# Two-layer hybrid forward pass with SSD, short convolution, gated recurrence and FFNs

A Trainium2 kernel in Tile, and a series of changes to it. Each change is traced through the code, then its result is given.

The kernel keeps activations transposed, with 128 features on the partitions and 1092 columns for a 1024-token prompt, a 4-column gap and a 64-token sample. `weights` loads a 128 by 1024 weight tile, splits it into float32r high and low parts, and `project` sums three partial products per k-tile into three PSUM banks of 364 columns each. `prefetch` stores split weights in `ahead` under a tuple key, and `project` pops that key or loads the tile itself. ScalarE evaluates the activations, VectorE does most of the elementwise work and the scans, GpSimd copies histories and issues many DMAs, and generators in `between` are stepped inside `product` so that SSD work runs between the matmuls. The on-chip buffers are pool tiles, and Tile derives the waits from the reads and writes of each tile.

## The inputs

The reference program's inputs, by name, type and shape:

~~~text
x_prompt: float32 [1, 1024, 1024]
x_sample: float32 [1, 64, 1024]
state_ssd_conv: float32 [1, 3, 1536]
state_ssd: float32 [1, 16, 64, 128]
state_sconv: float32 [1, 2, 1024]
state_lru_conv: float32 [1, 3, 1024]
state_lru: float32 [1, 1024]
state_ffn_conv: float32 [2, 1, 2, 2816]
norm_mix: float32 [2, 1024]
norm_ffn: float32 [2, 1024]
norm_final: float32 [1024]
ab_w_in: float32 [1024, 5648]
ssd_conv_w: float32 [4, 1536]
ssd_conv_b: float32 [1536]
ssd_dt_bias: float32 [16]
ssd_a_log: float32 [16]
ssd_d: float32 [16]
ssd_norm: float32 [1024]
sc_conv_w: float32 [3, 1024]
sc_conv_b: float32 [1024]
ab_w_out: float32 [2048, 1024]
lru_w_in: float32 [1024, 2048]
lru_conv_w: float32 [4, 1024]
lru_conv_b: float32 [1024]
lru_wa: float32 [4, 256, 256]
lru_ba: float32 [4, 256]
lru_wx: float32 [4, 256, 256]
lru_bx: float32 [4, 256]
lru_lambda: float32 [1024]
lru_w_out: float32 [1024, 1024]
ffn_w_in: float32 [2, 1024, 5632]
ffn_conv_w: float32 [2, 3, 2816]
ffn_conv_b: float32 [2, 2816]
ffn_w_out: float32 [2, 2816, 1024]
~~~

## The kernel

This version passes the check below.

~~~python
import numpy as np
import concourse.bacc as bacc
import concourse.bass as bass
import concourse.tile as tile
from concourse import mybir
from concourse.bass_utils import run_bass_kernel_spmd
F = mybir.dt.float32
R = mybir.dt.float32r
AF = mybir.ActivationFunctionType
OP = mybir.AluOpType
P = 128
D = 1024
KT = D // P
L = 1024
LS = 64
PAD = 4
S0 = L + PAD
T = S0 + LS
NB = 3
BL = T // NB
NCH = L // P
H = 16
FT = 22
EPS = 1e-6
CONVS = {"ssd": (12, 4), "sc": (8, 3), "lru": (8, 4), "ffn0": (FT, 3), "ffn1": (FT, 3)}
def columns():
    at, n = {}, 0
    for k in ("mix0", "mix1", "fn0", "fn1", "fin", "ssdn"):
        at[k] = n
        n += KT
    for k, (c, w) in CONVS.items():
        at[k + "_w"], at[k + "_b"], at[k + "_h"] = n, n + c * w, n + c * (w + 1)
        n += c * (2 * w)
    for k, c in (("ba", 8), ("bx", 8), ("lam", 8), ("st", 8), ("dsk", 8), ("dtb", 1), ("alog", 1)):
        at[k] = n
        n += c
    return at, n
AT, NPAR = columns()
def b3(t):
    return t[:, 0:T].rearrange("p (b n) -> p b n", b=NB)
def program(nc, tc, a, ctx):
    V, S, G, TE = nc.vector, nc.scalar, nc.gpsimd, nc.tensor
    const = ctx.enter_context(tc.tile_pool(name="const", bufs=1))
    sl = ctx.enter_context(tc.tile_pool(name="sl", bufs=1))
    wp = ctx.enter_context(tc.tile_pool(name="wp", bufs=1))
    sm = ctx.enter_context(tc.tile_pool(name="sm", bufs=1))
    pm = ctx.enter_context(tc.tile_pool(name="pm", bufs=2, space=bass.MemoryType.PSUM))
    pa = ctx.enter_context(tc.tile_pool(name="pa", bufs=2, space=bass.MemoryType.PSUM))
    dram = ctx.enter_context(tc.tile_pool(name="dram", bufs=1, space=bass.MemoryType.DRAM))
    n_of = {}
    def slot(tag, bufs, dt=F, cols=T):
        n_of[tag] = n_of.get(tag, 0) + 1
        return sl.tile([P, cols], dt, tag=tag, bufs=bufs, name=f"{tag}{n_of[tag]}")
    def xg(dt=R):
        return slot("xg", 16, dt)
    def xr(dt=F, cols=T):
        return slot("xr", 8, dt, cols)
    def ring(dt=F, cols=T):
        return slot("ring", 8, dt, cols)
    def wk(cols=T):
        return slot("wk", 5, F, cols)
    def conv_buffer():
        return slot("wk", 5, F, T + PAD)
    def small(shape, tag, bufs=1, dt=F):
        n_of[tag] = n_of.get(tag, 0) + 1
        return sm.tile(shape, dt, tag=tag, bufs=bufs, name=f"{tag}{n_of[tag]}")
    def psum():
        n_of["pm"] = n_of.get("pm", 0) + 1
        return pm.tile([P, NB, 512], F, tag="pm", name=f"pm{n_of['pm']}")
    def aux():
        n_of["pa"] = n_of.get("pa", 0) + 1
        return pa.tile([P, 4, P], F, tag="pa", name=f"pa{n_of['pa']}")
    def scratch(name, shape):
        return dram.tile(shape, F, name=name, tag=name)
    par = const.tile([P, NPAR], F, name="par")
    nc.scalar.dma_start(par, a["par"])
    idm = const.tile([P, 2, P], F, name="idm")
    nc.scalar.dma_start(idm, a["idm"])
    ident, tri = idm[:, 0], idm[:, 1]
    ones = const.tile([P, P], F, name="ones")
    G.memset(ones, 1.0)
    eps = const.tile([P, 1], F, name="eps")
    G.memset(eps, EPS)
    def col(key, i=0, n=1, rows=P):
        return par[0:rows, AT[key] + i:AT[key] + i + n]
    half = CONVS["ssd"][0] * (CONVS["ssd"][1] + 1)
    V.tensor_scalar_mul(col("ssd_w", 0, half), col("ssd_w", 0, half), 0.5)
    V.tensor_scalar_mul(col("ba", 0, 16), col("ba", 0, 16), 0.5)
    keep = {k: const.tile([P, n, 2, w - 1], F, name="keep_" + k) for k, (n, w) in CONVS.items()}
    keep_lru = const.tile([P, 8, 2], F, name="keep_lru")
    def weights(src):
        out = []
        for i in range(2):
            n = n_of["w"] = n_of.get("w", 0) + 1
            raw = wp.tile([P, 512], F, tag="raw", bufs=3, name=f"raw{n}")
            h = wp.tile([P, 512], R, tag="wh", bufs=6, name=f"wh{n}")
            l = wp.tile([P, 512], R, tag="wl", bufs=6, name=f"wl{n}")
            nc.sync.dma_start(raw, src[:, i * 512:(i + 1) * 512])
            S.activation(h, raw, AF.Copy)
            V.tensor_sub(l, raw, h.bitcast(F))
            out.append((h, l))
        return out
    def piece(w, j):
        at = slice(j % 4 * P, (j % 4 + 1) * P)
        return w[j // 4][0][:, at], w[j // 4][1][:, at]
    between, ticks = [], {"n": 0}
    def step():
        if between:
            try:
                next(between[0])
            except StopIteration:
                between.pop(0)
    def tick():
        ticks["n"] += 1
        if ticks["n"] % 2 == 0 or len(between) > 1:
            step()
    def rest():
        while between:
            step()
    def product(ps, terms):
        n = len(terms) * 3
        i = 0
        for (wh, wl), (xh, xl) in terms:
            for w, x in ((wh, xh), (wl, xh), (wh, xl)):
                for b in range(NB):
                    TE.matmul(ps[:, b, 0:BL], w, x[:, b * BL:(b + 1) * BL], start=i == 0, stop=i == n - 1)
                i += 1
            tick()
    ahead, split_last = {}, {}
    def prefetch(key):
        ahead[key] = weights(a[key[0]][key[1:]])
    def project(key, xs):
        if key not in ahead:
            prefetch(key)
        w = ahead.pop(key)
        ps = psum()
        product(ps, [(piece(w, k), xs[k]) for k in range(KT)])
        return ps[:, :, 0:BL]
    def split(src, make):
        h, l = make(R), make(R)
        S.activation(h, src, AF.Copy)
        V.tensor_sub(l, src, h.bitcast(F))
        return h, l
    def split_scaled(src, scale, make):
        h, l = make(R), make(R)
        S.activation(h, src, AF.Copy, scale=scale)
        split_last[0] = V.scalar_tensor_tensor(l, src, scale, h.bitcast(F), op0=OP.mult, op1=OP.subtract).ins
        return h, l
    def sum_square(ss, src, first, by=V):
        if first:
            S.activation(ss, src, AF.Square)
        else:
            sq = wk()
            S.activation(sq, src, AF.Square)
            by.tensor_add(ss, ss, sq)
    def rms(ss, width):
        v, r, out = wk(), wk(), ss
        for b in range(NB):
            at = slice(b * BL, (b + 1) * BL)
            ps = aux().rearrange("p a b -> p (a b)")[:, 0:BL]
            TE.matmul(ps, ones, ss[:, at], start=True, stop=True)
            rstd(ps, v[:, at], r[:, at], out[:, at], width)
        return out
    def rstd(sums, v, r, out, width):
        S.activation(r, sums, AF.Abs_reciprocal_sqrt, bias=eps, scale=1.0 / width)
        V.tensor_scalar(v, sums, 1.0 / width, EPS, op0=OP.mult, op1=OP.add)
        S.activation(out, r, AF.Square)
        V.scalar_tensor_tensor(out, out, -0.5, v, op0=OP.mult, op1=OP.mult)
        V.scalar_tensor_tensor(out, out, 1.5, r, op0=OP.add, op1=OP.mult)
    def history(cb, kind, i):
        n = CONVS[kind][1] - 1
        G.memset(cb[:, 0:PAD], 0.0)
        G.tensor_copy(cb[:, PAD + S0 - n:PAD + S0], col(kind + "_h", i * n, n))
    def conv(cb, kind, i, out):
        w = CONVS[kind][1]
        history(cb, kind, i)
        G.tensor_copy(keep[kind][:, i, 0], cb[:, PAD + L - w + 1:PAD + L])
        G.tensor_copy(keep[kind][:, i, 1], cb[:, PAD + T - w + 1:PAD + T])
        at = PAD - w + 1
        S.activation(out, cb[:, at:at + T], AF.Identity, bias=col(kind + "_b", i), scale=col(kind + "_w", i * w))
        for k in range(1, w):
            V.scalar_tensor_tensor(out, cb[:, at + k:at + k + T], col(kind + "_w", i * w + k), out, op0=OP.mult, op1=OP.add)
    def softplus(x, tmp1, tmp2):
        S.activation(tmp1, x, AF.Abs)
        V.tensor_scalar_min(tmp1, tmp1, 80.0)
        S.activation(tmp2, tmp1, AF.Exp, scale=-1.0)
        ln = softplus.ln
        S.activation(ln, tmp2, AF.Ln)
        V.tensor_add(tmp1, tmp1, ln)
        V.tensor_scalar(tmp1, tmp1, -1.0, 1.0, op0=OP.mult, op1=OP.add)
        V.tensor_mul(tmp2, tmp2, tmp1)
        V.tensor_scalar_add(tmp1, tmp2, 1.0)
        last = S.activation(ln, tmp1, AF.Ln).ins
        V.scalar_tensor_tensor(tmp1, tmp1, -1.0, tmp2, op0=OP.add, op1=OP.subtract)
        V.tensor_sub(ln, ln, tmp1)
        V.scalar_tensor_tensor(x, x, 0.0, ln, op0=OP.max, op1=OP.add)
        return last
    def chunk(xs, ws, XR, done=None):
        for m in range(KT):
            ps = psum()
            product(ps, [(piece(w, m), x) for w, x in zip(ws, xs)])
            V.tensor_add(b3(XR[m]), b3(XR[m]), ps[:, :, 0:BL])
            if done:
                done(m)
    class Next:
        def __init__(self, XR, key, make=None, spill=None):
            self.XR, self.key, self.xs, self.spill = XR, key, [], spill
        def __call__(self, m):
            self.xs.append(split_scaled(self.XR[m], col(self.key, m), xg))
            if self.spill is not None:
                nc.gpsimd.dma_start(self.spill[m], self.XR[m])
            if m == 0:
                self.ss = slot("ss", 2)
            sum_square(self.ss, self.XR[m], m == 0, G)
        def rs(self):
            return rms(self.ss, D)
    def chunks(n, produce, w_out, XR, done, after):
        tiles = {}
        def flush(i):
            ws = [weights(w_out[i]), weights(w_out[i + 1])]
            if i + 2 == n and after:
                prefetch(after)
            use = [tiles.pop(i), tiles.pop(i + 1)]
            if i + 2 == n and not after:
                done(use, ws)
            else:
                chunk(use, ws, XR, done if i + 2 == n else None)
        for i in range(n):
            tiles[i] = produce(i)
            if i % 2 == 0 and 2 <= i < n - 2:
                flush(i - 2)
        flush(n - 4)
        flush(n - 2)
    w_in = "ab_in"
    xin, XGs = [], []
    for k in range(KT):
        t = xr()
        nc.sync.dma_start(t, a["x"][:, k])
        xin.append(t)
        XGs.append(split_scaled(t, col("mix0", k), xg))
        if k == 0:
            prefetch((w_in, 0))
        if k == 2:
            prefetch((w_in, 6))
    ss = slot("ss", 2)
    with tc.issue_after(split_last[0]):
        for k in range(KT):
            sum_square(ss, xin[k], k == 0)
    ps_dt = project((w_in, 0), XGs)
    dt16 = ring()
    S.activation(b3(dt16)[0:H], ps_dt[0:H], AF.Copy)
    raw_z = wk()
    S.activation(b3(raw_z), project((w_in, 6), XGs), AF.Copy)
    prefetch((w_in, 8))
    RS = rms(ss, D)
    at_d = scratch("at_d", [H, T])
    al_d = scratch("al_d", [H, NCH + 1])
    t1, t2, t3, At, Mk = ring(), ring(), ring(), ring(), ring()
    r16 = slice(0, H)
    V.tensor_mul(dt16[r16], dt16[r16], RS[r16])
    V.tensor_scalar_add(dt16[r16], dt16[r16], col("dtb", rows=H))
    softplus.ln = t3[r16]
    with_dt = softplus(dt16[r16], t1[r16], t2[r16])
    an = small([H, 2], "an")
    S.activation(an[:, 0:1], col("alog", rows=H), AF.Exp)
    S.activation(an[:, 1:2], an[:, 0:1], AF.Ln)
    V.tensor_sub(an[:, 1:2], an[:, 1:2], col("alog", rows=H))
    V.tensor_scalar_add(an[:, 1:2], an[:, 1:2], -1.0)
    V.tensor_mul(an[:, 0:1], an[:, 0:1], an[:, 1:2])
    V.tensor_scalar_mul(t1[r16], dt16[r16], an[:, 0:1])
    G.memset(Mk[r16], 1.0)
    G.memset(Mk[r16, 0:L].rearrange("p (c n) -> p c n", n=P)[:, :, 0:1], 0.0)
    G.memset(Mk[r16, L:L + 1], 0.0)
    G.memset(Mk[r16, S0:S0 + 1], 0.0)
    V.tensor_tensor_scan(At[r16], Mk[r16], t1[r16], 0.0, op0=OP.mult, op1=OP.add)
    nc.gpsimd.dma_start(at_d, At[r16])
    ends = small([H, NCH + 1], "ends")
    V.tensor_copy(ends[:, 0:NCH], At[r16, 0:L].rearrange("p (c n) -> p c n", n=P)[:, :, P - 1])
    V.tensor_copy(ends[:, NCH:], At[r16, T - 1:T])
    nc.gpsimd.dma_start(al_d, ends)
    cd = small([P, H, NCH + 1], "cd")
    nc.gpsimd.dma_start(cd, al_d.partition_broadcast(P))
    at_t = small([P, NCH + 1, H], "at_t")
    dt_t = small([P, NCH + 1, H], "dt_t")
    dd_t = small([P, NCH + 1, H], "dd_t")
    def by_token():
        for _ in range(16):
            yield
        for src, dst in ((At, at_t), (dt16, dt_t)):
            pt = aux().rearrange("p a b -> p (a b)")
            G.memset(dst[LS:P, NCH], 0.0)
            for c in range(NCH):
                TE.transpose(pt[:, c * H:(c + 1) * H], src[r16, c * P:(c + 1) * P], ident[r16, r16])
            TE.transpose(pt[0:LS, NCH * H:(NCH + 1) * H], src[r16, S0:T], ident[r16, r16])
            S.activation(dst[:, 0:NCH].rearrange("p c h -> p (c h)"), pt[:, 0:NCH * H], AF.Copy)
            S.activation(dst[0:LS, NCH], pt[0:LS, NCH * H:(NCH + 1) * H], AF.Copy)
            yield
        V.tensor_sub(dd_t, cd.rearrange("p h c -> p c h"), at_t)
        V.tensor_scalar_min(dd_t, dd_t, 0.0)
        S.activation(dd_t, dd_t, AF.Exp)
        V.tensor_mul(dd_t, dd_t, dt_t)
        S.activation(cd, cd, AF.Exp)
    def silu_conv(i, ps, make):
        cb = conv_buffer()
        V.tensor_mul(b3(cb[:, PAD:]), ps, b3(RS))
        out = make()
        conv(cb, "ssd", i, out)
        S.activation(cb[:, 0:T], out, AF.Tanh)
        V.scalar_tensor_tensor(out, cb[:, 0:T], 1.0, out, op0=OP.add, op1=OP.mult)
        return out
    groups = {}
    def group_bc(g):
        bt = silu_conv(8 + g, project((w_in, 1 + 2 * g), XGs), xr)
        ct = silu_conv(10 + g, project((w_in, 2 + 2 * g), XGs), xr)
        return bt, ct
    def group_prepare(g, bt, ct):
        cb_m = xr()
        btok = xr(cols=L)
        btok_s = small([LS, P], "btok_s", 2)
        for q in range(2):
            pq, pb = aux(), aux()
            for j in range(4):
                c = slice((4 * q + j) * P, (4 * q + j + 1) * P)
                TE.matmul(pq[:, j], bt[:, c], ct[:, c], start=True, stop=True)
                TE.transpose(pb[:, j], bt[:, c], ident)
            at = slice(4 * q * P, 4 * (q + 1) * P)
            V.tensor_mul(cb_m[:, at].rearrange("p (c n) -> p c n", n=P), pq, tri[:, None, :].to_broadcast([P, 4, P]))
            S.activation(btok[:, at].rearrange("p (c n) -> p c n", n=P), pb, AF.Copy)
            yield
        pq = aux()
        TE.matmul(pq[0:LS, 0, 0:LS], bt[:, S0:T], ct[:, S0:T], start=True, stop=True)
        TE.transpose(pq[0:LS, 1], bt[:, S0:T], ident)
        V.tensor_mul(cb_m[0:LS, S0:T], pq[0:LS, 0, 0:LS], tri[0:LS, 0:LS])
        S.activation(btok_s, pq[0:LS, 1], AF.Copy)
        yield
        groups[g] = (ct, cb_m, btok, btok_s)
    yz_d = scratch("yz_d", [KT, P, T])
    ssz = {}
    def heads(i, xs, zz):
        h0 = 2 * i
        Ra, Rb, Re = ring(), ring(), ring()
        nc.gpsimd.dma_start(Ra, at_d[h0:h0 + 1, :].to_broadcast([P, T]))
        nc.gpsimd.dma_start(Rb, at_d[h0 + 1:h0 + 2, :].to_broadcast([P, T]))
        nc.gpsimd.dma_start(Re[0:64], at_d[h0:h0 + 1, :].to_broadcast([64, T]))
        nc.gpsimd.dma_start(Re[64:P], at_d[h0 + 1:h0 + 2, :].to_broadcast([64, T]))
        st = small([P, P], "st", 1)
        nc.gpsimd.dma_start(st, a["state_ssd"][:, i])
        yield
        ct, cb_m, btok, btok_s = groups[i // 4]
        def by_head(t, n, c0, rows=P):
            return t[0:rows, c0:c0 + n, h0:h0 + 2].unsqueeze(3).to_broadcast([rows, n, 2, 64])
        def four(t):
            return t.rearrange("p c (h d) -> p c h d", h=2)
        for h, Rt in ((h0, Ra), (h0 + 1, Rb)):
            for c in range(NCH):
                S.activation(Rt[:, c * P:(c + 1) * P], Rt[:, c * P:(c + 1) * P], AF.Relu, bias=at_t[:, c, h:h + 1], scale=-1.0)
            S.activation(Rt[0:LS, S0:T], Rt[0:LS, S0:T], AF.Relu, bias=at_t[0:LS, NCH, h:h + 1], scale=-1.0)
            S.activation(Rt[:, 0:L], Rt[:, 0:L], AF.Exp, scale=-1.0)
            S.activation(Rt[0:LS, S0:T], Rt[0:LS, S0:T], AF.Exp, scale=-1.0)
            V.tensor_mul(Rt[:, 0:L], Rt[:, 0:L], cb_m[:, 0:L])
            V.tensor_mul(Rt[0:LS, S0:T], Rt[0:LS, S0:T], cb_m[0:LS, S0:T])
        S.activation(Re, Re, AF.Exp)
        Xd, Xe = ring(cols=L), ring(cols=L)
        Xds, Xes = small([LS, P], "xds", 1), small([LS, P], "xes", 1)
        Xdv, Xev = Xd.rearrange("p (c n) -> p c n", n=P), Xe.rearrange("p (c n) -> p c n", n=P)
        for q in range(2):
            pt = aux()
            for j in range(4):
                TE.transpose(pt[:, j], xs[:, (4 * q + j) * P:(4 * q + j + 1) * P], ident)
            V.tensor_mul(four(Xdv[:, 4 * q:4 * q + 4]), four(pt), by_head(dt_t, 4, 4 * q))
            V.tensor_mul(four(Xev[:, 4 * q:4 * q + 4]), four(pt), by_head(dd_t, 4, 4 * q))
            yield
        pt = aux()
        TE.transpose(pt[0:LS, 0], xs[:, S0:T], ident)
        V.tensor_mul(four(Xds[:, None, :]), four(pt[0:LS, 0:1]), by_head(dt_t, 1, NCH, LS))
        V.tensor_mul(four(Xes[:, None, :]), four(pt[0:LS, 0:1]), by_head(dd_t, 1, NCH, LS))
        yield
        Hs = ring(cols=L)
        for q in range(2):
            p_s = aux()
            for j in range(4):
                c = 4 * q + j
                TE.matmul(p_s[:, j], btok[:, c * P:(c + 1) * P], Xe[:, c * P:(c + 1) * P], start=True, stop=True)
            for j in range(4):
                c = 4 * q + j
                if c == 0:
                    V.tensor_copy(Hs[:, 0:P], p_s[:, 0])
                    continue
                for k in range(2):
                    o = slice(c * P + 64 * k, c * P + 64 * k + 64)
                    before = slice((c - 1) * P + 64 * k, (c - 1) * P + 64 * k + 64)
                    V.scalar_tensor_tensor(Hs[:, o], Hs[:, before], cd[:, h0 + k, c:c + 1], p_s[:, j, 64 * k:64 * k + 64], op0=OP.mult, op1=OP.add)
            yield
        nc.gpsimd.dma_start(a["o_p_ssd"][:, i], Hs[:, L - P:L])
        p_s = aux()
        TE.matmul(p_s[:, 0], btok_s, Xes, start=True, stop=True)
        Hn = small([P, P], "hn", 1)
        for k in range(2):
            V.scalar_tensor_tensor(Hn[:, 64 * k:64 * k + 64], st[:, 64 * k:64 * k + 64], cd[:, h0 + k, NCH:], p_s[:, 0, 64 * k:64 * k + 64], op0=OP.mult, op1=OP.add)
        nc.gpsimd.dma_start(a["o_s_ssd"][:, i], Hn)
        yield
        for q in range(3):
            pd = aux()
            n = 4 if q < 2 else 1
            for j in range(n):
                c = 4 * q + j
                for k, Rt in ((0, Ra), (1, Rb)):
                    if q < 2:
                        TE.matmul(pd[64 * k:64 * k + 64, j], Xd[:, c * P + 64 * k:c * P + 64 * k + 64], Rt[:, c * P:(c + 1) * P], start=True, stop=True)
                    else:
                        TE.matmul(pd[64 * k:64 * k + 64, 0, 0:LS], Xds[:, 64 * k:64 * k + 64], Rt[0:LS, S0:T], start=True, stop=True)
            at = slice(4 * q * P, 4 * (q + 1) * P) if q < 2 else slice(S0, T)
            out = xs[:, at].rearrange("p (c n) -> p c n", c=n)
            V.scalar_tensor_tensor(out, out, col("dsk", i), pd[:, 0:n, 0:P if q < 2 else LS], op0=OP.mult, op1=OP.add)
            yield
        for q in range(3):
            po = aux()
            cs = [c for c in range(4 * q, 4 * q + 4) if 0 < c < NCH]
            for c in cs:
                TE.matmul(po[:, c % 4], Hs[:, (c - 1) * P:c * P], ct[:, c * P:(c + 1) * P], start=True, stop=True)
            if q == 2:
                TE.matmul(po[:, 0, 0:LS], st, ct[:, S0:T], start=True, stop=True)
                V.tensor_mul(Re[:, S0:T], Re[:, S0:T], po[:, 0, 0:LS])
            else:
                r = Re[:, cs[0] * P:(cs[-1] + 1) * P].rearrange("p (c n) -> p c n", n=P)
                V.tensor_mul(r, r, po[:, cs[0] % 4:cs[-1] % 4 + 1])
            yield
        V.tensor_add(xs[:, P:T], xs[:, P:T], Re[:, P:T])
        V.scalar_tensor_tensor(zz, zz, 0.5, xs, op0=OP.mult, op1=OP.mult)
        nc.gpsimd.dma_start(yz_d[i], zz)
        if not ssz:
            ssz[0] = slot("ss", 2)
            sum_square(ssz[0], zz, True)
        else:
            sum_square(ssz[0], zz, False)
    def z_tile(i):
        if i == 0:
            zz = raw_z
            V.tensor_mul(zz, zz, RS)
        else:
            zz = wk()
            V.tensor_mul(b3(zz), project((w_in, 6 + 2 * i), XGs), b3(RS))
        t = wk()
        S.activation(t, zz, AF.Tanh, scale=0.5)
        V.scalar_tensor_tensor(zz, t, 1.0, zz, op0=OP.add, op1=OP.mult)
        return zz
    ysc_d = scratch("ysc_d", [KT, P, T])
    def short_conv(i, now):
        ps = project((w_in, 21 + 3 * i), XGs)
        between.extend(now)
        t = wk()
        V.tensor_mul(b3(t), ps, b3(RS))
        V.tensor_mul(t, t, RS)
        ps = project((w_in, 22 + 3 * i), XGs)
        cb = conv_buffer()
        V.tensor_mul(b3(cb[:, PAD:]), ps, b3(t))
        conv(cb, "sc", i, t)
        V.tensor_mul(t, t, RS)
        ps = project((w_in, 23 + 3 * i), XGs)
        V.tensor_mul(b3(t), ps, b3(t))
        nc.gpsimd.dma_start(ysc_d[i], t)
    z1 = z_tile(0)
    bc = group_bc(0)
    between.extend([by_token(), group_prepare(0, *bc)])
    for i in range(8):
        zz = z1
        z1 = z_tile(i + 1) if i < 7 else None
        xs = silu_conv(i, project((w_in, 5 + 2 * i), XGs), ring)
        if i == 3:
            bc = group_bc(1)
        now = heads(i, xs, zz)
        next(now)
        short_conv(i, [group_prepare(1, *bc), now] if i == 3 else [now])
    XR, RS2 = [], {}
    for m in range(KT):
        t = xr()
        nc.gpsimd.dma_start(t, a["x"][:, m])
        XR.append(t)
    def ab_tile(i):
        y = wk()
        if i < 8:
            nc.gpsimd.dma_start(y, ysc_d[i])
        else:
            nc.gpsimd.dma_start(y, yz_d[i - 8])
            V.scalar_tensor_tensor(y, y, col("ssdn", i - 8), RS2[0], op0=OP.mult, op1=OP.mult)
        if i == 6:
            rest()
            RS2[0] = rms(ssz[0], D)
        return split(y, ring)
    def ffn(layer, XGs, rs, XR, done, after):
        kind = f"ffn{layer}"
        state = {}
        def make(f):
            ps = project(("f_in", layer, 2 * f), XGs)
            if f == 0:
                prefetch(("f_in", layer, 1))
                state["rs"] = rs()
            RS = state["rs"]
            cb = conv_buffer()
            V.tensor_mul(b3(cb[:, PAD:]), ps, b3(RS))
            g = wk()
            conv(cb, kind, f, g)
            S.activation(g, g, AF.Gelu_apprx_tanh)
            V.tensor_mul(g, g, RS)
            ps = project(("f_in", layer, 2 * f + 1), XGs)
            hh = wk()
            V.tensor_mul(b3(hh), ps, b3(g))
            return split(hh, ring)
        chunks(FT, make, a["f_out"][layer], XR, done, after)
    nxt = Next(XR, "fn0")
    chunks(16, ab_tile, a["ab_out"], XR, nxt, ("f_in", 0, 0))
    x_d = scratch("x_d", [KT, P, T])
    last, nxt = nxt, Next(XR, "mix1", spill=x_d)
    ffn(0, last.xs, last.rs, XR, nxt, ("lru_in", 8))
    XGs = nxt.xs
    sp = small([P, 8], "sp")
    u1, u2, u3 = small([P, 8], "u1"), small([P, 8], "u2"), small([P, 8], "u3")
    with tc.issue_after(split_last[0]):
        V.tensor_scalar_mul(sp, col("lam", 0, 8), -1.0)
    softplus.ln = u3
    softplus(sp, u1, u2)
    sp2, sp4 = small([P, 8], "sp2"), small([P, 8], "sp4")
    V.tensor_scalar_mul(sp2, sp, 2.0)
    V.tensor_scalar_mul(sp4, sp, -4.0)
    hs_d = scratch("hs_d", [KT, P, T])
    state = {}
    def xb_tiles(hd):
        out = []
        for j in range(2):
            i = 2 * hd + j
            ps = project(("lru_in", 8 + i), XGs)
            if i == 0:
                prefetch(("lru_in", 9))
                state["rs"] = nxt.rs()
            cb = conv_buffer()
            V.tensor_mul(b3(cb[:, PAD:]), ps, b3(state["rs"]))
            xb = xr()
            conv(cb, "lru", i, xb)
            out.append(xb)
        return out
    def gate_tiles(hd):
        out = []
        for j in range(2):
            ps = project(("lru_in", 2 * hd + j), XGs)
            g = ring()
            V.tensor_mul(b3(g), ps, b3(state["rs"]))
            S.activation(g, g, AF.Gelu_apprx_tanh)
            out.append(g)
        return out
    def gates(hd, xb, sx, nx):
        ax = weights(a["lru_ax"][hd])
        def part(o):
            ps = psum()
            product(ps, [(piece(ax, 4 * k + o), sx[k]) for k in range(2)])
            return ps[:, :, 0:BL]
        us = []
        for j in range(2):
            i = 2 * hd + j
            s, u = xr(), xr()
            S.activation(b3(s), part(j), AF.Tanh, bias=col("ba", i), scale=0.5)
            S.activation(b3(u), part(2 + j), AF.Tanh, bias=col("bx", i), scale=0.5)
            us.append((s, u))
        nsx = [split(t, ring) for t in nx] if nx else None
        gs = gate_tiles(hd)
        for j in range(2):
            i = 2 * hd + j
            s, u = us[j]
            V.scalar_tensor_tensor(u, u, 1.0, xb[j], op0=OP.add, op1=OP.mult)
            a0, q = wk(), wk()
            S.activation(a0, s, AF.Exp, bias=sp4[:, i:i + 1], scale=sp4[:, i:i + 1])
            S.activation(s, s, AF.Tanh, bias=sp2[:, i:i + 1], scale=sp2[:, i:i + 1])
            V.tensor_scalar_add(q, s, 1.0)
            V.scalar_tensor_tensor(q, a0, 1.0, q, op0=OP.add, op1=OP.mult)
            V.tensor_scalar(q, q, -0.25, 1.0, op0=OP.mult, op1=OP.add)
            V.scalar_tensor_tensor(q, a0, 1.0, q, op0=OP.add, op1=OP.mult)
            S.activation(s, s, AF.Sqrt)
            V.tensor_scalar(a0, q, 2.0, -1.0, op0=OP.mult, op1=OP.add)
            V.tensor_mul(s, s, q)
            V.tensor_mul(u, u, s)
            G.memset(a0[:, L:S0], 0.0)
            G.memset(u[:, L:S0], 0.0)
            G.tensor_copy(u[:, S0 - 1:S0], col("st", i))
            V.tensor_tensor_scan(s, a0, u, 0.0, op0=OP.mult, op1=OP.add)
            G.tensor_copy(keep_lru[:, i, 0:1], s[:, L - 1:L])
            G.tensor_copy(keep_lru[:, i, 1:2], s[:, T - 1:T])
            V.tensor_mul(gs[j], gs[j], s)
            nc.gpsimd.dma_start(hs_d[i], gs[j])
        return nsx
    xb = xb_tiles(0)
    sx = [split(t, ring) for t in xb]
    for hd in range(4):
        nx = xb_tiles(hd + 1) if hd < 3 else None
        sx = gates(hd, xb, sx, nx)
        xb = nx
    XR = []
    for m in range(KT):
        t = xr()
        nc.gpsimd.dma_start(t, x_d[m])
        XR.append(t)
    def c_tile(i):
        g = wk()
        nc.gpsimd.dma_start(g, hs_d[i])
        return split(g, ring)
    nxt = Next(XR, "fn1")
    chunks(8, c_tile, a["lru_out"], XR, nxt, ("f_in", 1, 0))
    def finish(xs, ws):
        ss = slot("ss", 2)
        RS = slot("ss", 2)
        blocks = [slice(b * BL, (b + 1) * BL) for b in range(NB)]
        sqs, ys = [xg(F) for _ in range(KT)], [xg(F) for _ in range(KT)]
        def accumulate(b, ms):
            at = blocks[b]
            ps = psum()
            for j, m in enumerate(ms):
                i = 0
                for w, (xh, xl) in zip(ws, xs):
                    wh, wl = piece(w, m)
                    for wx, x in ((wh, xh), (wl, xh), (wh, xl)):
                        TE.matmul(ps[:, j, 0:BL], wx, x[:, at], start=i == 0, stop=i == 5)
                        i += 1
            for j, m in enumerate(ms):
                V.tensor_add(XR[m][:, at], XR[m][:, at], ps[:, j, 0:BL])
                S.activation(sqs[m][:, at], XR[m][:, at], AF.Square)
                if b < NB - 1 and m:
                    G.tensor_add(ss[:, at], (ss if m > 1 else sqs[0])[:, at], sqs[m][:, at])
        def chain(b):
            at = blocks[b]
            pt = aux().rearrange("p a b -> p (a b)")[:, 0:BL]
            if b < NB - 1:
                TE.matmul(pt, ones, ss[:, at], start=True, stop=True)
            else:
                for m in range(KT):
                    TE.matmul(pt, ones, sqs[m][:, at], start=m == 0, stop=m == KT - 1)
            v, r = wk(), wk()
            rstd(pt, v[:, at], r[:, at], RS[:, at], D)
        def results(b):
            at = blocks[b]
            on_pool = (1, 4, 7) if b < NB - 1 else ()
            for m in on_pool:
                S.activation(ys[m][:, at], XR[m][:, at], AF.Copy, scale=col("fin", m))
            for m in range(KT):
                y = ys[m][:, at]
                if m in on_pool:
                    G.tensor_mul(y, y, RS[:, at])
                else:
                    V.scalar_tensor_tensor(y, XR[m][:, at], col("fin", m), RS[:, at], op0=OP.mult, op1=OP.mult)
                (nc.gpsimd if m in on_pool else nc.sync).dma_start(a["o_y"][:, m, at], y)
        thirds = (range(0, 3), range(3, 6), range(6, KT))
        for b in range(NB):
            for k, ms in enumerate(thirds):
                accumulate(b, ms)
                if b == 1 and k == 1:
                    chain(0)
        chain(1)
        results(0)
        chain(2)
        results(1)
        results(2)
    last = nxt
    ffn(1, last.xs, last.rs, XR, finish, None)
    for k in keep:
        nc.gpsimd.dma_start(a["o_keep_" + k], keep[k].rearrange("p a b c -> p (a b c)"))
    nc.gpsimd.dma_start(a["o_lru"], keep_lru.rearrange("p a b -> p (a b)"))
def tiles_of(w):
    m = w.shape[1] // P
    return np.ascontiguousarray(w.reshape(KT, P, m, P).transpose(2, 1, 0, 3).reshape(m, P, KT * P))
def by_partition(v):
    v = np.asarray(v)
    n = v.shape[-1] // P
    v = v.reshape(v.shape[:-1] + (n, P))
    return np.moveaxis(v, (-1, -2), (0, 1))
def layout(x):
    x = {k: np.asarray(v) for k, v in x.items()}
    xt = np.zeros((T, D), np.float32)
    xt[0:L] = x["x_prompt"][0]
    xt[S0:T] = x["x_sample"][0]
    out = {"x": np.ascontiguousarray(xt.T.reshape(KT, P, T).transpose(1, 0, 2))}
    par = np.zeros((P, NPAR), np.float32)
    def put(key, v):
        v = np.asarray(v).reshape(v.shape[0], -1)
        par[0:v.shape[0], AT[key]:AT[key] + v.shape[1]] = v
    for key, v in (("mix0", x["norm_mix"][0]), ("mix1", x["norm_mix"][1]), ("fn0", x["norm_ffn"][0]), ("fn1", x["norm_ffn"][1]),
                   ("fin", x["norm_final"]), ("ssdn", x["ssd_norm"])):
        put(key, by_partition(v))
    for key, w, b, st in (("ssd", x["ssd_conv_w"], x["ssd_conv_b"], x["state_ssd_conv"][0]),
                          ("sc", x["sc_conv_w"], x["sc_conv_b"], x["state_sconv"][0]),
                          ("lru", x["lru_conv_w"], x["lru_conv_b"], x["state_lru_conv"][0]),
                          ("ffn0", x["ffn_conv_w"][0], x["ffn_conv_b"][0], x["state_ffn_conv"][0, 0]),
                          ("ffn1", x["ffn_conv_w"][1], x["ffn_conv_b"][1], x["state_ffn_conv"][1, 0])):
        n, k = CONVS[key]
        put(key + "_w", by_partition(w))
        put(key + "_b", by_partition(b))
        put(key + "_h", by_partition(st))
    put("ba", by_partition(x["lru_ba"].reshape(-1)))
    put("bx", by_partition(x["lru_bx"].reshape(-1)))
    put("lam", by_partition(x["lru_lambda"]))
    put("st", by_partition(x["state_lru"][0]))
    put("dsk", by_partition(np.repeat(x["ssd_d"], 64)))
    put("dtb", x["ssd_dt_bias"][:, None])
    put("alog", x["ssd_a_log"][:, None])
    out["par"] = par
    idm = np.zeros((P, 2, P), np.float32)
    idm[:, 0] = np.eye(P)
    idm[:, 1] = np.triu(np.ones((P, P)))
    out["idm"] = idm
    out["state_ssd"] = np.ascontiguousarray(x["state_ssd"][0].transpose(2, 0, 1).reshape(P, 8, P))
    w = x["ab_w_in"]
    wdt = np.zeros((D, P), np.float32)
    wdt[:, 0:H] = w[:, 2560:2576]
    parts = [tiles_of(wdt)]
    z, xs, bb, cc = tiles_of(w[:, 0:1024]), tiles_of(w[:, 1024:2048]), tiles_of(w[:, 2048:2304]), tiles_of(w[:, 2304:2560])
    gb, gc, sh = tiles_of(w[:, 2576:3600]), tiles_of(w[:, 3600:4624]), tiles_of(w[:, 4624:5648])
    parts.append(np.stack([bb, cc], 1).reshape(4, P, 1024))
    parts.append(np.stack([xs, z], 1).reshape(16, P, 1024))
    parts.append(np.stack([gc, sh, gb], 1).reshape(24, P, 1024))
    out["ab_in"] = np.concatenate(parts)
    wo = x["ab_w_out"].reshape(16, P, D)
    out["ab_out"] = np.concatenate([wo[8:], wo[:8]])
    out["lru_in"] = tiles_of(x["lru_w_in"])
    ax = np.stack([x["lru_wa"], x["lru_wx"]], 2).reshape(4, 2, P, 512)
    out["lru_ax"] = np.ascontiguousarray(ax.transpose(0, 2, 1, 3).reshape(4, P, 1024))
    out["lru_out"] = np.ascontiguousarray(x["lru_w_out"].reshape(8, P, D))
    fi = x["ffn_w_in"]
    out["f_in"] = np.stack([np.stack([tiles_of(fi[l][:, :2816]), tiles_of(fi[l][:, 2816:])], 1).reshape(2 * FT, P, 1024) for l in range(2)])
    out["f_out"] = np.ascontiguousarray(x["ffn_w_out"].reshape(2, FT, P, D))
    return out
OUTS = {"o_y": (P, KT, T), "o_p_ssd": (P, 8, P), "o_s_ssd": (P, 8, P), "o_lru": (P, 16)}
OUTS.update({"o_keep_" + k: (P, n * 2 * (w - 1)) for k, (n, w) in CONVS.items()})
def unlayout(r):
    y = np.ascontiguousarray(r["o_y"].transpose(2, 1, 0).reshape(T, D))
    def states(name):
        s = r["o_" + name].reshape(P, 16, 64)
        return np.ascontiguousarray(s.transpose(1, 2, 0))[None]
    def kept(k):
        n, w = CONVS[k]
        t = r["o_keep_" + k].reshape(P, n, 2, w - 1)
        return np.ascontiguousarray(t.transpose(2, 3, 1, 0).reshape(2, w - 1, n * P))
    lru = np.ascontiguousarray(r["o_lru"].reshape(P, 8, 2).transpose(2, 1, 0).reshape(2, 1, D))
    kc, ks, kl, f0, f1 = (kept(k) for k in ("ssd", "sc", "lru", "ffn0", "ffn1"))
    seqs = []
    for s, ssd in ((0, states("p_ssd")), (1, states("s_ssd"))):
        seqs.append((kc[s:s + 1], ssd, ks[s:s + 1], kl[s:s + 1], lru[s], np.stack([f0[s:s + 1], f1[s:s + 1]])))
    return (y[None, 0:L], y[None, S0:T]) + seqs[0] + seqs[1]
def build(nc, arrays):
    from contextlib import ExitStack
    ap = {k: nc.dram_tensor(k, v.shape, F, kind="ExternalInput").ap() for k, v in arrays.items()}
    for k, s in OUTS.items():
        ap[k] = nc.dram_tensor(k, s, F, kind="ExternalOutput").ap()
    with tile.TileContext(nc) as tc, ExitStack() as ctx:
        program(nc, tc, ap, ctx)
def kernel(**inputs):
    arrays = layout(inputs)
    nc = bacc.Bacc("TRN2", target_bir_lowering=False, num_devices=1)
    build(nc, arrays)
    r = run_bass_kernel_spmd(nc, [arrays], core_ids=[0])
    return unlayout(r.results[0])
~~~

## The check

Each version is built for the chip and then run in the instruction-level simulator with its race detector on. The run must end, and the outputs must be finite and agree with the reference within bounds. A version can fail by a data race (a PSUM bank conflict among them), a semaphore race, a deadlock, NaN or inf, wrong values, a read of memory that it has not written, or a refusal by the build. The simulator fills memory that was never written with NaN and refuses most reads of bytes that still belong to an earlier tile. Tile gives a tile its slot at its first write; tiles of one tag take their slots in the order in which the code first writes them, while other ready work may be reordered; a deadlock over slots is found when the kernel is built.

## Change 1, to the kernel above

~~~diff
--- before.py
+++ after.py
@@ -190,11 +190,10 @@
         V.tensor_scalar(tmp1, tmp1, -1.0, 1.0, op0=OP.mult, op1=OP.add)
         V.tensor_mul(tmp2, tmp2, tmp1)
         V.tensor_scalar_add(tmp1, tmp2, 1.0)
-        last = S.activation(ln, tmp1, AF.Ln).ins
+        S.activation(ln, tmp1, AF.Ln)
         V.scalar_tensor_tensor(tmp1, tmp1, -1.0, tmp2, op0=OP.add, op1=OP.subtract)
         V.tensor_sub(ln, ln, tmp1)
         V.scalar_tensor_tensor(x, x, 0.0, ln, op0=OP.max, op1=OP.add)
-        return last
     def chunk(xs, ws, XR, done=None):
         for m in range(KT):
             ps = psum()
@@ -239,19 +238,29 @@
         xin.append(t)
         XGs.append(split_scaled(t, col("mix0", k), xg))
         if k == 0:
-            prefetch((w_in, 0))
+            raw_dt = wp.tile([P, 512], F, tag="raw", bufs=3, name="raw_dt")[:, 0:3 * H * KT].rearrange("p (k n) -> p k n", k=KT)
+            w_dt = wp.tile([P, 512], R, tag="wh", bufs=6, name="w_dt")[:, 0:3 * H * KT].rearrange("p (k n) -> p k n", k=KT)
+            nc.sync.dma_start(raw_dt, a["w_dt"])
+            S.activation(w_dt, raw_dt, AF.Copy)
+            V.tensor_sub(w_dt[:, :, 2 * H:], raw_dt[:, :, 2 * H:], w_dt[:, :, 0:H].bitcast(F))
         if k == 2:
-            prefetch((w_in, 6))
+            prefetch((w_in, 5))
     ss = slot("ss", 2)
     with tc.issue_after(split_last[0]):
         for k in range(KT):
             sum_square(ss, xin[k], k == 0)
-    ps_dt = project((w_in, 0), XGs)
+    ps = psum()
+    for k in range(KT):
+        for i in range(2):
+            for b in range(NB):
+                TE.matmul(ps[0:3 * H, b, 0:BL], w_dt[:, k], XGs[k][i][:, b * BL:(b + 1) * BL], start=k + i == 0, stop=k + i == KT)
     dt16 = ring()
-    S.activation(b3(dt16)[0:H], ps_dt[0:H], AF.Copy)
+    S.activation(b3(dt16)[0:H], ps[0:H, :, 0:BL], AF.Copy)
+    V.tensor_add(b3(dt16)[0:H], b3(dt16)[0:H], ps[32:32 + H, :, 0:BL])
     raw_z = wk()
-    S.activation(b3(raw_z), project((w_in, 6), XGs), AF.Copy)
-    prefetch((w_in, 8))
+    S.activation(b3(raw_z), project((w_in, 5), XGs), AF.Copy)
+    prefetch((w_in, 0))
+    prefetch((w_in, 1))
     RS = rms(ss, D)
     at_d = scratch("at_d", [H, T])
     al_d = scratch("al_d", [H, NCH + 1])
@@ -260,7 +269,7 @@
     V.tensor_mul(dt16[r16], dt16[r16], RS[r16])
     V.tensor_scalar_add(dt16[r16], dt16[r16], col("dtb", rows=H))
     softplus.ln = t3[r16]
-    with_dt = softplus(dt16[r16], t1[r16], t2[r16])
+    softplus(dt16[r16], t1[r16], t2[r16])
     an = small([H, 2], "an")
     S.activation(an[:, 0:1], col("alog", rows=H), AF.Exp)
     S.activation(an[:, 1:2], an[:, 0:1], AF.Ln)
@@ -310,8 +319,8 @@
         return out
     groups = {}
     def group_bc(g):
-        bt = silu_conv(8 + g, project((w_in, 1 + 2 * g), XGs), xr)
-        ct = silu_conv(10 + g, project((w_in, 2 + 2 * g), XGs), xr)
+        bt = silu_conv(8 + g, project((w_in, 2 * g), XGs), xr)
+        ct = silu_conv(10 + g, project((w_in, 1 + 2 * g), XGs), xr)
         return bt, ct
     def group_prepare(g, bt, ct):
         cb_m = xr()
@@ -439,14 +448,14 @@
             V.tensor_mul(zz, zz, RS)
         else:
             zz = wk()
-            V.tensor_mul(b3(zz), project((w_in, 6 + 2 * i), XGs), b3(RS))
+            V.tensor_mul(b3(zz), project((w_in, 5 + 2 * i), XGs), b3(RS))
         t = wk()
         S.activation(t, zz, AF.Tanh, scale=0.5)
         V.scalar_tensor_tensor(zz, t, 1.0, zz, op0=OP.add, op1=OP.mult)
         return zz
     ysc_d = scratch("ysc_d", [KT, P, T])
     def short_conv(i, now):
-        ps = project((w_in, 21 + 3 * i), XGs)
+        ps = project((w_in, 20 + 3 * i), XGs)
         between.extend(now)
         t = wk()
         V.tensor_mul(b3(t), ps, b3(RS))
@@ -456,7 +465,7 @@
         V.tensor_mul(b3(cb[:, PAD:]), ps, b3(t))
         conv(cb, "sc", i, t)
         V.tensor_mul(t, t, RS)
-        ps = project((w_in, 23 + 3 * i), XGs)
+        ps = project((w_in, 22 + 3 * i), XGs)
         V.tensor_mul(b3(t), ps, b3(t))
         nc.gpsimd.dma_start(ysc_d[i], t)
     z1 = z_tile(0)
@@ -465,7 +474,7 @@
     for i in range(8):
         zz = z1
         z1 = z_tile(i + 1) if i < 7 else None
-        xs = silu_conv(i, project((w_in, 5 + 2 * i), XGs), ring)
+        xs = silu_conv(i, project((w_in, 4 + 2 * i), XGs), ring)
         if i == 3:
             bc = group_bc(1)
         now = heads(i, xs, zz)
@@ -705,9 +714,10 @@
     out["idm"] = idm
     out["state_ssd"] = np.ascontiguousarray(x["state_ssd"][0].transpose(2, 0, 1).reshape(P, 8, P))
     w = x["ab_w_in"]
-    wdt = np.zeros((D, P), np.float32)
-    wdt[:, 0:H] = w[:, 2560:2576]
-    parts = [tiles_of(wdt)]
+    wdt = np.zeros((P, KT, 3 * H), np.float32)
+    wdt[:, :, 0:H] = wdt[:, :, 2 * H:] = w[:, 2560:2576].reshape(KT, P, H).transpose(1, 0, 2)
+    out["w_dt"] = wdt
+    parts = []
     z, xs, bb, cc = tiles_of(w[:, 0:1024]), tiles_of(w[:, 1024:2048]), tiles_of(w[:, 2048:2304]), tiles_of(w[:, 2304:2560])
     gb, gc, sh = tiles_of(w[:, 2576:3600]), tiles_of(w[:, 3600:4624]), tiles_of(w[:, 4624:5648])
     parts.append(np.stack([bb, cc], 1).reshape(4, P, 1024))
~~~

The change computes the dt projection from a packed 48-column `w_dt` in place of the first tile of `ab_in`, drops that tile in `layout`, and renumbers most `project` and `prefetch` keys. Two things are to be checked: whether rows 0 to 15 and 32 to 47 of `ps` together hold the full split product, and whether each key, `short_conv`'s three included, names its intended tile in `parts`.

In `layout`, columns 0:16 and 32:48 of each `wdt` block hold the dt weights and 16:32 hold zero. `S.activation(w_dt, raw_dt, AF.Copy)` rounds all 48, and `V.tensor_sub` overwrites 32:48 with the rounding remainder. Each k multiplies these columns by `XGs[k][0]` and `XGs[k][1]`. Rows 0 to 15 of `ps` thus sum high weights times both halves, rows 32 to 47 low weights times both, and `V.tensor_add` joins them. The dt product is complete.

`parts` now has 4 + 16 + 24 = 44 tiles: B and C at 0 to 3, xs at `4 + 2 * i`, z at `5 + 2 * i`, then gc, sh, gb at 20, 21, 22 plus `3 * i`. Prefetches 5, 0 and 1, `group_bc`, `z_tile` and the heads loop agree. In `short_conv` the first and third keys are `20 + 3 * i` and `22 + 3 * i`, but the second is still `22 + 3 * i`.

That second call reads gb, in range up to tile 43. `cb` holds gc times gb, and no call reads sh. `conv` copies its tail into `keep["sc"]`, and `ysc_d` carries the wrong product through `ab_out` into `XR`.

Verdict: it gives wrong values.

Result: the version gave wrong values.

~~~text
output 0 (1, 1024, 1024): relative error 5.655e-01 (under 2e-2 is asked for); farthest at (0, 985, 553): -8.396576881408691 for 15.205909729003906
output 1 (1, 64, 1024): relative error 5.575e-01 (under 2e-2 is asked for); farthest at (0, 34, 198): 25.20001792907715 for 0.4869298040866852
output 2 (1, 3, 1536): relative error 5.937e-07 (under 2e-2 is asked for); farthest at (0, 0, 253): -3.566992998123169 for -3.5669972896575928
output 3 (1, 16, 64, 128): relative error 2.754e-06 (under 2e-2 is asked for); farthest at (0, 8, 28, 78): 0.7603504061698914 for 0.7603437900543213
output 4 (1, 2, 1024): relative error 1.383e+00 (under 2e-2 is asked for); farthest at (0, 1, 195): 1.839401364326477 for -7.224603652954102
[cut]
~~~

## Change 2, to the kernel above

~~~diff
--- before.py
+++ after.py
@@ -451,7 +451,7 @@
         t = wk()
         V.tensor_mul(b3(t), ps, b3(RS))
         V.tensor_mul(t, t, RS)
-        ps = project((w_in, 22 + 3 * i), XGs)
+        ps = project((w_in, 21 + 3 * i), XGs)
         cb = conv_buffer()
         V.tensor_mul(b3(cb[:, PAD:]), ps, b3(t))
         conv(cb, "sc", i, t)
~~~

The change makes the second `project` call in `short_conv` read tile `21 + 3 * i` of `ab_in` where it read `22 + 3 * i`. Two things are to be checked: whether the three keys in `short_conv` name the gc, sh and gb tiles in the order `layout` stacks them, and whether each `project` call finds its own weights after `ahead.pop(key)`.

`layout` puts 1 dt tile, 4 B and C tiles and 16 xs and z tiles ahead of `np.stack([gc, sh, gb], 1)`, so that stack begins at index 21. Feature tile i has gc at `21 + 3 * i`, sh at `22 + 3 * i` and gb at `23 + 3 * i`. The three keys in `short_conv` are now `21 + 3 * i`, `21 + 3 * i` and `23 + 3 * i`. The second names gc again, and no call names an sh tile.

In `project`, a key missing from `ahead` is loaded by `prefetch`, and `ahead.pop(key)` removes it. The earlier prefetched keys of `ab_in` are 0, 6 and 8, none of them a gc key. The first call with `21 + 3 * i` loads and pops it, so the second loads the same tile afresh. Each call does get the weights of its own key, and every index lies below 45.

The key itself is therefore what breaks. `t` holds gc times `RS` twice, and `V.tensor_mul(b3(cb[:, PAD:]), ps, b3(t))` multiplies it by gc, not sh. `conv` filters that square, saves its tail in `keep["sc"]`, and `ysc_d` takes it into the residual stream.

Verdict: it gives wrong values.

Result: the version gave wrong values.

~~~text
output 0 (1, 1024, 1024): relative error 6.590e-01 (under 2e-2 is asked for); farthest at (0, 751, 753): 14.771679878234863 for -14.46258544921875
output 1 (1, 64, 1024): relative error 6.500e-01 (under 2e-2 is asked for); farthest at (0, 59, 772): -3.175506114959717 for 21.89486312866211
output 2 (1, 3, 1536): relative error 5.937e-07 (under 2e-2 is asked for); farthest at (0, 0, 253): -3.566992998123169 for -3.5669972896575928
output 3 (1, 16, 64, 128): relative error 2.706e-06 (under 2e-2 is asked for); farthest at (0, 8, 28, 78): 0.7603502869606018 for 0.7603437900543213
output 4 (1, 2, 1024): relative error 2.042e+00 (under 2e-2 is asked for); farthest at (0, 1, 490): 13.498957633972168 for -7.647414207458496
[cut]
~~~

## Change 3, to the kernel above

~~~diff
--- before.py
+++ after.py
@@ -190,11 +190,10 @@
         V.tensor_scalar(tmp1, tmp1, -1.0, 1.0, op0=OP.mult, op1=OP.add)
         V.tensor_mul(tmp2, tmp2, tmp1)
         V.tensor_scalar_add(tmp1, tmp2, 1.0)
-        last = S.activation(ln, tmp1, AF.Ln).ins
+        S.activation(ln, tmp1, AF.Ln)
         V.scalar_tensor_tensor(tmp1, tmp1, -1.0, tmp2, op0=OP.add, op1=OP.subtract)
         V.tensor_sub(ln, ln, tmp1)
         V.scalar_tensor_tensor(x, x, 0.0, ln, op0=OP.max, op1=OP.add)
-        return last
     def chunk(xs, ws, XR, done=None):
         for m in range(KT):
             ps = psum()
@@ -239,19 +238,29 @@
         xin.append(t)
         XGs.append(split_scaled(t, col("mix0", k), xg))
         if k == 0:
-            prefetch((w_in, 0))
+            raw_dt = wp.tile([P, 512], F, tag="raw", bufs=3, name="raw_dt")[:, 0:3 * H * KT].rearrange("p (k n) -> p k n", k=KT)
+            w_dt = wp.tile([P, 512], R, tag="wh", bufs=6, name="w_dt")[:, 0:3 * H * KT].rearrange("p (k n) -> p k n", k=KT)
+            nc.sync.dma_start(raw_dt, a["w_dt"])
+            S.activation(w_dt, raw_dt, AF.Copy)
+            V.tensor_sub(w_dt[:, :, 2 * H:], raw_dt[:, :, 2 * H:], w_dt[:, :, 0:H].bitcast(F))
         if k == 2:
-            prefetch((w_in, 6))
+            prefetch((w_in, 5))
     ss = slot("ss", 2)
     with tc.issue_after(split_last[0]):
         for k in range(KT):
             sum_square(ss, xin[k], k == 0)
-    ps_dt = project((w_in, 0), XGs)
+    ps = psum()
+    for k in range(KT):
+        for i in range(2):
+            for b in range(NB):
+                TE.matmul(ps[0:3 * H, b, 0:BL], w_dt[:, k], XGs[k][i][:, b * BL:(b + 1) * BL], start=k + i == 0, stop=k + i == KT)
     dt16 = ring()
-    S.activation(b3(dt16)[0:H], ps_dt[0:H], AF.Copy)
+    S.activation(b3(dt16)[0:H], ps[0:H, :, 0:BL], AF.Copy)
+    V.tensor_add(b3(dt16)[0:H], b3(dt16)[0:H], ps[32:32 + H, :, 0:BL])
     raw_z = wk()
-    S.activation(b3(raw_z), project((w_in, 6), XGs), AF.Copy)
-    prefetch((w_in, 8))
+    S.activation(b3(raw_z), project((w_in, 5), XGs), AF.Copy)
+    prefetch((w_in, 0))
+    prefetch((w_in, 1))
     RS = rms(ss, D)
     at_d = scratch("at_d", [H, T])
     al_d = scratch("al_d", [H, NCH + 1])
@@ -260,7 +269,7 @@
     V.tensor_mul(dt16[r16], dt16[r16], RS[r16])
     V.tensor_scalar_add(dt16[r16], dt16[r16], col("dtb", rows=H))
     softplus.ln = t3[r16]
-    with_dt = softplus(dt16[r16], t1[r16], t2[r16])
+    softplus(dt16[r16], t1[r16], t2[r16])
     an = small([H, 2], "an")
     S.activation(an[:, 0:1], col("alog", rows=H), AF.Exp)
     S.activation(an[:, 1:2], an[:, 0:1], AF.Ln)
@@ -310,8 +319,8 @@
         return out
     groups = {}
     def group_bc(g):
-        bt = silu_conv(8 + g, project((w_in, 1 + 2 * g), XGs), xr)
-        ct = silu_conv(10 + g, project((w_in, 2 + 2 * g), XGs), xr)
+        bt = silu_conv(8 + g, project((w_in, 2 * g), XGs), xr)
+        ct = silu_conv(10 + g, project((w_in, 1 + 2 * g), XGs), xr)
         return bt, ct
     def group_prepare(g, bt, ct):
         cb_m = xr()
@@ -439,24 +448,24 @@
             V.tensor_mul(zz, zz, RS)
         else:
             zz = wk()
-            V.tensor_mul(b3(zz), project((w_in, 6 + 2 * i), XGs), b3(RS))
+            V.tensor_mul(b3(zz), project((w_in, 5 + 2 * i), XGs), b3(RS))
         t = wk()
         S.activation(t, zz, AF.Tanh, scale=0.5)
         V.scalar_tensor_tensor(zz, t, 1.0, zz, op0=OP.add, op1=OP.mult)
         return zz
     ysc_d = scratch("ysc_d", [KT, P, T])
     def short_conv(i, now):
-        ps = project((w_in, 21 + 3 * i), XGs)
+        ps = project((w_in, 20 + 3 * i), XGs)
         between.extend(now)
         t = wk()
         V.tensor_mul(b3(t), ps, b3(RS))
         V.tensor_mul(t, t, RS)
-        ps = project((w_in, 22 + 3 * i), XGs)
+        ps = project((w_in, 21 + 3 * i), XGs)
         cb = conv_buffer()
         V.tensor_mul(b3(cb[:, PAD:]), ps, b3(t))
         conv(cb, "sc", i, t)
         V.tensor_mul(t, t, RS)
-        ps = project((w_in, 23 + 3 * i), XGs)
+        ps = project((w_in, 22 + 3 * i), XGs)
         V.tensor_mul(b3(t), ps, b3(t))
         nc.gpsimd.dma_start(ysc_d[i], t)
     z1 = z_tile(0)
@@ -465,7 +474,7 @@
     for i in range(8):
         zz = z1
         z1 = z_tile(i + 1) if i < 7 else None
-        xs = silu_conv(i, project((w_in, 5 + 2 * i), XGs), ring)
+        xs = silu_conv(i, project((w_in, 4 + 2 * i), XGs), ring)
         if i == 3:
             bc = group_bc(1)
         now = heads(i, xs, zz)
@@ -705,9 +714,10 @@
     out["idm"] = idm
     out["state_ssd"] = np.ascontiguousarray(x["state_ssd"][0].transpose(2, 0, 1).reshape(P, 8, P))
     w = x["ab_w_in"]
-    wdt = np.zeros((D, P), np.float32)
-    wdt[:, 0:H] = w[:, 2560:2576]
-    parts = [tiles_of(wdt)]
+    wdt = np.zeros((P, KT, 3 * H), np.float32)
+    wdt[:, :, 0:H] = wdt[:, :, 2 * H:] = w[:, 2560:2576].reshape(KT, P, H).transpose(1, 0, 2)
+    out["w_dt"] = wdt
+    parts = []
     z, xs, bb, cc = tiles_of(w[:, 0:1024]), tiles_of(w[:, 1024:2048]), tiles_of(w[:, 2048:2304]), tiles_of(w[:, 2304:2560])
     gb, gc, sh = tiles_of(w[:, 2576:3600]), tiles_of(w[:, 3600:4624]), tiles_of(w[:, 4624:5648])
     parts.append(np.stack([bb, cc], 1).reshape(4, P, 1024))
~~~

The change computes the dt projection from a packed 48-column `w_dt`, drops the dt tile from `ab_in` in `layout`, and lowers the remaining `project` keys of `ab_in` by one. Two things are to be checked: whether every `project` and `prefetch` key names its intended tile in the shortened `parts`, and whether the `start` and `stop` flags and the two row ranges read from `ps` give the complete dt sum.

`parts` now begins with the B and C stack, so its 44 tiles are B and C at 0 to 3, xs at `4 + 2 * i`, z at `5 + 2 * i`, and gc, sh, gb at `20 + 3 * i`, `21 + 3 * i`, `22 + 3 * i`. `group_bc` uses `2 * g` and `1 + 2 * g`, `z_tile` uses `5 + 2 * i`, the heads loop `4 + 2 * i`, and `short_conv` 20, 21, 22 plus `3 * i`. Prefetch 5 serves `raw_z`, and 0 and 1 serve `group_bc(0)`. Every key names its tile.

For each b, `start` holds only at k = 0, i = 0, and `stop` only at k = 7, i = 1, where k + i is 8. Each b has its own 512-column bank, and the PSUM page of the Trainium skill says that a first matmul clears the bank's written-bits over the quadrants it writes, here both quadrants of the 48 rows.

Columns 0:16 of `w_dt` are rounded weights and 32:48 the remainder, each multiplied by both halves of `XGs[k]`. `S.activation` copies rows 0 to 15 into `dt16`, and `V.tensor_add` adds rows 32 to 47, so all four partial products are summed. `w_dt` gives back its `wh` slot after these matmuls, which wait for no later prefetch.

Verdict: it passes the check.

Result: the version passed the check.

## Change 4, to the kernel above

~~~diff
--- before.py
+++ after.py
@@ -190,11 +190,10 @@
         V.tensor_scalar(tmp1, tmp1, -1.0, 1.0, op0=OP.mult, op1=OP.add)
         V.tensor_mul(tmp2, tmp2, tmp1)
         V.tensor_scalar_add(tmp1, tmp2, 1.0)
-        last = S.activation(ln, tmp1, AF.Ln).ins
+        S.activation(ln, tmp1, AF.Ln)
         V.scalar_tensor_tensor(tmp1, tmp1, -1.0, tmp2, op0=OP.add, op1=OP.subtract)
         V.tensor_sub(ln, ln, tmp1)
         V.scalar_tensor_tensor(x, x, 0.0, ln, op0=OP.max, op1=OP.add)
-        return last
     def chunk(xs, ws, XR, done=None):
         for m in range(KT):
             ps = psum()
@@ -260,7 +259,7 @@
     V.tensor_mul(dt16[r16], dt16[r16], RS[r16])
     V.tensor_scalar_add(dt16[r16], dt16[r16], col("dtb", rows=H))
     softplus.ln = t3[r16]
-    with_dt = softplus(dt16[r16], t1[r16], t2[r16])
+    softplus(dt16[r16], t1[r16], t2[r16])
     an = small([H, 2], "an")
     S.activation(an[:, 0:1], col("alog", rows=H), AF.Exp)
     S.activation(an[:, 1:2], an[:, 0:1], AF.Ln)
@@ -310,8 +309,8 @@
         return out
     groups = {}
     def group_bc(g):
-        bt = silu_conv(8 + g, project((w_in, 1 + 2 * g), XGs), xr)
-        ct = silu_conv(10 + g, project((w_in, 2 + 2 * g), XGs), xr)
+        bt = silu_conv(8 + g, project((w_in, 2 * g), XGs), xr)
+        ct = silu_conv(10 + g, project((w_in, 1 + 2 * g), XGs), xr)
         return bt, ct
     def group_prepare(g, bt, ct):
         cb_m = xr()
@@ -439,24 +438,24 @@
             V.tensor_mul(zz, zz, RS)
         else:
             zz = wk()
-            V.tensor_mul(b3(zz), project((w_in, 6 + 2 * i), XGs), b3(RS))
+            V.tensor_mul(b3(zz), project((w_in, 5 + 2 * i), XGs), b3(RS))
         t = wk()
         S.activation(t, zz, AF.Tanh, scale=0.5)
         V.scalar_tensor_tensor(zz, t, 1.0, zz, op0=OP.add, op1=OP.mult)
         return zz
     ysc_d = scratch("ysc_d", [KT, P, T])
     def short_conv(i, now):
-        ps = project((w_in, 21 + 3 * i), XGs)
+        ps = project((w_in, 20 + 3 * i), XGs)
         between.extend(now)
         t = wk()
         V.tensor_mul(b3(t), ps, b3(RS))
         V.tensor_mul(t, t, RS)
-        ps = project((w_in, 22 + 3 * i), XGs)
+        ps = project((w_in, 21 + 3 * i), XGs)
         cb = conv_buffer()
         V.tensor_mul(b3(cb[:, PAD:]), ps, b3(t))
         conv(cb, "sc", i, t)
         V.tensor_mul(t, t, RS)
-        ps = project((w_in, 23 + 3 * i), XGs)
+        ps = project((w_in, 22 + 3 * i), XGs)
         V.tensor_mul(b3(t), ps, b3(t))
         nc.gpsimd.dma_start(ysc_d[i], t)
     z1 = z_tile(0)
@@ -465,7 +464,7 @@
     for i in range(8):
         zz = z1
         z1 = z_tile(i + 1) if i < 7 else None
-        xs = silu_conv(i, project((w_in, 5 + 2 * i), XGs), ring)
+        xs = silu_conv(i, project((w_in, 4 + 2 * i), XGs), ring)
         if i == 3:
             bc = group_bc(1)
         now = heads(i, xs, zz)
@@ -705,9 +704,10 @@
     out["idm"] = idm
     out["state_ssd"] = np.ascontiguousarray(x["state_ssd"][0].transpose(2, 0, 1).reshape(P, 8, P))
     w = x["ab_w_in"]
-    wdt = np.zeros((D, P), np.float32)
-    wdt[:, 0:H] = w[:, 2560:2576]
-    parts = [tiles_of(wdt)]
+    wdt = np.zeros((P, KT, 3 * H), np.float32)
+    wdt[:, :, 0:H] = wdt[:, :, 2 * H:] = w[:, 2560:2576].reshape(KT, P, H).transpose(1, 0, 2)
+    out["w_dt"] = wdt
+    parts = []
     z, xs, bb, cc = tiles_of(w[:, 0:1024]), tiles_of(w[:, 1024:2048]), tiles_of(w[:, 2048:2304]), tiles_of(w[:, 2304:2560])
     gb, gc, sh = tiles_of(w[:, 2576:3600]), tiles_of(w[:, 3600:4624]), tiles_of(w[:, 4624:5648])
     parts.append(np.stack([bb, cc], 1).reshape(4, P, 1024))
~~~

The change makes `layout` emit `w_dt` and drop the dt tile from `ab_in`, lowers the keys in `group_bc`, `z_tile`, `short_conv` and the heads loop by one, and removes `softplus`'s unused return value. Two things are to be checked: whether the weights loaded by `prefetch((w_in, 8))` release their slots in time, and whether the tiles read for `ps_dt` and `raw_z` are the dt and first z weights.

`prefetch((w_in, 8))` takes two of the six `wh` slots and two of the six `wl` slots. `z_tile(1)` now asks for key `5 + 2 * i` = 7, so key 8 stays in `ahead` until the heads loop reaches i = 2, where `4 + 2 * i` is 8. Thirteen `project` calls come between: 0, 1, 7, 4, 20, 21, 22, 9, 6, 23, 24, 25 and 11. Each needs two of the four remaining slots per tag, and none reads key 8's tiles. Those slots come free as matmuls finish, so nothing closes a circle, and key 8 is then xs tile 2 as wanted.

`parts` is now `[]` before the B and C stack, so index 0 is the first B tile, 4 is xs 0, 5 is z 0 and 6 is xs 1. `ps_dt = project((w_in, 0), XGs)` is unchanged, and its rows 0 to 15 are B features. `w_dt` is emitted, but no line of `program` reads it.

`raw_z` still uses `project((w_in, 6), XGs)`, which is xs 1. The step sizes in `dt16`, and with them the decays and SSD states, are computed from B, and head pair 0 is gated by xs 1. The values are wrong.

Verdict: it gives wrong values.

Result: the version gave wrong values.

~~~text
output 0 (1, 1024, 1024): relative error 8.450e-01 (under 2e-2 is asked for); farthest at (0, 208, 94): 16.947397232055664 for -24.426855087280273
output 1 (1, 64, 1024): relative error 8.418e-01 (under 2e-2 is asked for); farthest at (0, 53, 104): 19.2534122467041 for -14.021636009216309
output 2 (1, 3, 1536): relative error 3.409e-07 (under 2e-2 is asked for); farthest at (0, 0, 1386): -2.495286703109741 for -2.495288372039795
output 3 (1, 16, 64, 128): relative error 1.189e+00 (under 2e-2 is asked for); farthest at (0, 14, 24, 23): 0.3402763903141022 for 2.9723305702209473
output 4 (1, 2, 1024): relative error 4.814e-07 (under 2e-2 is asked for); farthest at (0, 0, 11): -0.8717350959777832 for -0.871738612651825
[cut]
~~~
